# A change to a kernel

A Trainium2 kernel in raw Bass. Each change is traced through the code before it is run; then its result is given, and at the end why.

## The inputs

From the reference program:

~~~python
D_MODEL = 1024
BATCH = 1
SEQ = 512
DEPTH = 1
D_MIX = D_MODEL
CONV_CH = D_MIX // 2
CONV_GROUPS = 8
CONV_K = 3
ATT_HEADS = 8
ATT_W = D_MIX - CONV_CH
HEAD_DIM = ATT_W // ATT_HEADS
Q_BLOCK = 128
PROJ_COLS = 3 * CONV_CH + 3 * ATT_W + ATT_HEADS
PEER_HEADS = 8
N_KEYS = 128
N_EXPERTS = N_KEYS * N_KEYS
PEER_TOPK = 16
D_KEY = 256
TOKEN_CHUNK = 128
EPS = 1e-6
kernel_name = "hymba_conv_fox_peer_adaln_block"
_drawn_inputs = setup_inputs
def setup_inputs(seed: int = 0) -> dict:
    key = jax.random.key(seed)
    ks = jax.random.split(key, 17)
    nrm = jax.random.normal
    f32 = jnp.float32
    return {
        "x": nrm(ks[0], (BATCH, SEQ, D_MODEL), f32),
        "c": nrm(ks[1], (BATCH, D_MODEL), f32),
        "w_ada": nrm(ks[2], (DEPTH, D_MODEL, 6 * D_MODEL), f32) * (0.5 * D_MODEL ** -0.5),
        "b_ada": 0.01 * nrm(ks[3], (DEPTH, 6 * D_MODEL), f32),
        "norm1_g": 1.0 + 0.02 * nrm(ks[4], (DEPTH, D_MODEL), f32),
        "w_in": nrm(ks[5], (DEPTH, D_MODEL, PROJ_COLS), f32) * D_MODEL ** -0.5,
        "b_fgate": jax.random.uniform(ks[6], (DEPTH, ATT_HEADS), f32, 1.0, 4.0),
        "conv_w": nrm(ks[7], (DEPTH, CONV_K, CONV_CH), f32) * CONV_K ** -0.5,
        "q_norm_g": 1.0 + 0.02 * nrm(ks[8], (DEPTH, HEAD_DIM), f32),
        "k_norm_g": 1.0 + 0.02 * nrm(ks[9], (DEPTH, HEAD_DIM), f32),
        "w_out": nrm(ks[10], (DEPTH, D_MIX, D_MODEL), f32) * D_MIX ** -0.5,
        "norm2_g": 1.0 + 0.02 * nrm(ks[11], (DEPTH, D_MODEL), f32),
        "w_peer_q": nrm(ks[12], (DEPTH, D_MODEL, PEER_HEADS * D_KEY), f32) * D_MODEL ** -0.5,
        "sub_keys_1": nrm(ks[13], (DEPTH, N_KEYS, D_KEY // 2), f32) * (D_KEY // 2) ** -0.5,
        "sub_keys_2": nrm(ks[14], (DEPTH, N_KEYS, D_KEY // 2), f32) * (D_KEY // 2) ** -0.5,
        "expert_u": nrm(ks[15], (DEPTH, N_EXPERTS, D_MODEL), f32) * D_MODEL ** -0.5,
        "expert_v": nrm(ks[16], (DEPTH, N_EXPERTS, D_MODEL), f32) * 0.5,
    }
def setup_inputs(seed=0):
    import zlib
    import numpy as np
    out = dict(_drawn_inputs(seed))
    spreads = {}
    factors = {'b_ada': 3.659,
     'norm1_g': 4.715,
     'q_norm_g': 64.0,
     'k_norm_g': 64.0,
     'norm2_g': 39.632,
     'b_fgate': 16.799}
    for name, (base, spread) in spreads.items():
        noise = np.random.default_rng([zlib.crc32(name.encode()), seed]).standard_normal(out[name].shape)
        drawn = base * np.exp(spread * noise) if base else spread * noise
        out[name] = __import__('jax').numpy.asarray(drawn.astype(out[name].dtype))
    for name, factor in factors.items():
        out[name] = (out[name] * factor).astype(out[name].dtype)
    return out
~~~

## The kernel

This version passes the check below. Parts that the changes do not touch are left out, as marked.

~~~python
from contextlib import ExitStack
import concourse.bass as bass
from concourse import mybir
F32 = mybir.dt.float32
F32R = mybir.dt.float32r
BF16 = mybir.dt.bfloat16
U32 = mybir.dt.uint32
ALU = mybir.AluOpType
ACT = mybir.ActivationFunctionType
AX = mybir.AxisListType
P = 128
D = 1024
T = 512
DK = D // P
TT = T // P
HEADS = 8
HD = 64
CT = 4
TOPK = 16
NK = 128
PH = 8
EPS = 1e-6
LOWEST = -3.0e38
MASKED = -1.0e30
RING = 4
C_V, C_Q, C_CONV, C_OUT, C_PEER, C_U, C_E = 0, 4, 12, 24, 32, 48, 176
ADA = 48
ADA_LATE = 32
ADA_RING = 2
TOK_GROUP = 8
TOK_BLOCK = 32
GROUP = 4
U_A1, U_A2, U_B, U_C = 4, 52, 56, 120
B_BODY = 8
SM_C, SM_BADA, SM_G1, SM_G2, SM_CW, SM_GQ, SM_GK, SM_BF = 0, 8, 56, 64, 72, 84, 85, 86
SM_N = SM_BF + 1
def build(nc, x_t, small, w_fg, sub_keys, w_ada, w_front, out_t):
    gelu_dram = nc.dram_tensor("gelu_spill", (NK, P, T), F32).ap()
    gate_dram = nc.dram_tensor("gate_spill", (T // TOK_BLOCK, P, NK * TOK_BLOCK), F32).ap()
    with ExitStack() as ctx:
        def sb(name, shape, dt):
            return ctx.enter_context(nc.sbuf_tensor(name, shape, dt))
        def sem(name):
            return ctx.enter_context(nc.semaphore(name))
        raw = sb("raw", [P, RING, D], F32)
        whi = sb("whi", [P, RING, D], F32R)
        wlo = sb("wlo", [P, RING, D], F32R)
        xt = sb("xt", [P, DK, T], F32)
        ahi = sb("ahi", [P, DK, T], F32R)
        alo = sb("alo", [P, DK, T], F32R)
        sm = sb("sm", [P, SM_N], F32)
        mod = sb("mod", [P, ADA], F32)
        gs = sb("gs", [P, 2, DK], F32)
        silu = sb("silu", [P, 3, DK], F32)
        gqs = sb("gqs", [P, 1], F32)
        eps = sb("eps", [P, 1], F32)
        keys = sb("keys", [P, 2, NK], F32)
        ident = sb("ident", [P, P], F32)
# ... lines 59 to 66 left out
        def at(name, kib, shape, dt):
            n = 4 if dt != BF16 else 2
            for d in shape[1:]:
                n *= d
            assert area + kib * 1024 + n <= nc.sbuf_usable_end, (name, area, kib, n, nc.sbuf_usable_end)
            return nc.alloc_sbuf_tensor_at(name, shape, dt, offset=int(area + kib * 1024))
        ada1 = at("ada1", 0, [P, 2 * DK, D], F32)
        adasum1 = at("adasum1", 66, [P, 2, 2, D // 2], F32)
# ... lines 75 to 82 left out
        vt = at("vt", 48, [P, TT, T], F32)
        probs = [[at(f"probs{b}_{q}", 56 + 5 * b + q * (q + 1) / 4, [P, (q + 1) * P], F32) for q in range(TT)]
                 for b in range(2)]
        probs_t = [at(f"probs_t{k}", 66 + (0, 2, 3.5, 4.5)[k], [P, T - k * P], F32) for k in range(TT)]
        decay = at("decay", 71, [P, 2, T], F32)
        pick = at("pick", 75, [HEADS, HEADS * P], F32)
        zbuf = at("zbuf", 79, [P, T + 2], F32)
        neg_f = at("neg_f", 81.25, [HEADS, T], F32)
        sq = at("sq", 85.25, [P, 2, T], F32)
        sqsum = at("sqsum", 89.25, [P, T], F32)
        std = at("std", 91.25, [P, 2, T], F32)
        rstd = at("rstd", 95.25, [P, T], F32)
        hraw = at("hraw", 97.25, [P, 2, T], F32)
        ada2 = at("ada2", 83.25, [P, ADA_RING, D], F32)
        adasum2 = at("adasum2", 91.25, [P, D], F32)
        yconv = at("yconv", 95.25, [P, T], F32)
        cgate = at("cgate", 97.25, [P, T], F32)
        taps = at("taps", 99.25, [P, T], F32)
        pq = at("pq", 64, [P, 2, T], F32)
        scores = at("scores", 22, [P, TT, 2 * PH * NK], F32)
        picked = at("picked", 8, [P, 3, T], F32)
        slots = at("slots", 14, [P, 2, T], F32)
        gate_hi = at("gate_hi", 18, [P, T], F32R)
# ... lines 106 to 131 left out
        ps = ctx.enter_context(nc.psum_tensor("ps", [P, 8, 512], F32))
# ... lines 133 to 146 left out
        ada2_in = [sem(f"ada2_in{k}") for k in range(ADA_RING)]
        ada2_used = sem("ada2_used")
        adasum_done = sem("adasum_done")
        mod_ready = sem("mod_ready")
        sq_ready = sem("sq_ready")
        sq_summed = sem("sq_summed")
        sq_added = sem("sq_added")
        ss_ready = sem("ss_ready")
        eps_ready = sem("eps_ready")
        std_ready = sem("std_ready")
        hraw_ready = sem("hraw_ready")
        ahi_ready = sem("ahi_ready")
# ... lines 159 to 211 left out
        stored = sem("stored")
        def sh(part, k):
            return mod[:, part * DK + k:part * DK + k + 1]
        before, twice = 2, (2, 5)
        def step_chunks(h):
            first = before + h + sum(h > k for k in twice)
            return [first] + ([first + 1] if h in twice else [])
        def chunks_to_take(h):
            return [before - 1] if h == 0 else step_chunks(h - 1)
        def conv_bank(n):
            return (6, 5)[n] if n < before else n % 2
        def conv_taken(n):
            return ((cgate_ready, z_ready, yconv_ready)[n % 3], n // 3 + 1)
        def group_gates(s, half):
            t0 = s % GROUP * TOK_GROUP + half * 4
            return gblock[:, s // GROUP, :].rearrange("p (i t) -> p t i", t=TOK_BLOCK)[:, t0:t0 + 4, :]
        def group_sums(part, half):
            both = ps[:, 2 * half:2 * half + 2, :].rearrange("p b (t n) -> p (b t) n", n=2 * NK)
            return both[:, :, part * NK:(part + 1) * NK]
        block = ctx.enter_context(nc.Block())
        @block.sync
        def _(sp):
            def load(c, slot, lo_before):
                if lo_before is not None:
                    sp.wait_ge(lo_ready, lo_before)
                sp.dma_start(raw[:, slot, :], w_front[c]).then_inc(raw_loaded[slot], 16)
            def load_front(c):
                load(c, c % RING, c - RING + 1 if c >= RING else None)
            sp.dma_start(sm[:, :], small).then_inc(small_in, 16)
            sp.dma_start(xt[:, :, :], x_t).then_inc(x_in, 16)
            def ada_rows(k, part):
                return w_ada[k * P:(k + 1) * P, part * D:(part + 1) * D]
            for half in range(2):
                for k in range(DK):
                    rows = w_ada[k * P:(k + 1) * P, 0:2 * D].rearrange("p (s c) -> p s c", s=2)
                    sp.dma_start(ada1[:, half * DK + k, :].rearrange("p (s c) -> p s c", s=2),
                                 rows[:, :, half * D // 2:(half + 1) * D // 2]).then_inc(ada1_in[half * DK + k], 16)
                    if half and k == DK // 2:
                        load_front(2)
                if half == 0:
                    load_front(0)
                    load_front(1)
            load_front(3)
            sp.wait_ge(ada1_summed, 2)
            sp.dma_start(wfg[:, :], w_fg).then_inc(wfg_in, 16)
            sp.dma_start(keys[:, :, :], sub_keys).then_inc(keys_in, 16)
            for c in range(RING, C_CONV + before + RING):
                load_front(c)
            sp.wait_ge(qk_ready, 2 * CT)
            def ada_load(a):
                if a >= ADA_RING:
                    sp.wait_ge(ada2_used, a - ADA_RING + 1)
                sp.dma_start(ada2[:, a % ADA_RING, :], ada_rows(a % DK, 2 + a // DK)).then_inc(ada2_in[a % ADA_RING], 16)
            for h in range(HEADS):
                ada_load(4 * h)
                ada_load(4 * h + 1)
                for n in step_chunks(h):
                    load_front(C_CONV + n + RING)
                ada_load(4 * h + 2)
                ada_load(4 * h + 3)
            for c in range(C_OUT + RING, C_U + 7):
                load_front(c)
            def u_step(e, q, s):
                load(C_U + 7 + e, (s + 3) % RING, C_U + 4 + e)
                sp.wait_ge(gelu_done, e + 3)
                sp.dma_start(gelu_dram[e], gout[:, s, :]).then_inc(gelu_stored[s], 16)
            def gate_store(b, buf):
                sp.wait_ge(scat_added, 8 * b + 10)
                sp.dma_start(gate_dram[b], gblock[:, buf, :]).then_inc(gate_stored[buf], 16)
            with sp.Fori(0, U_B // RING) as i:
                for s in range(RING):
                    u_step(i * RING + s, i, s)
            with sp.Fori(0, (U_C - U_B) // B_BODY) as i:
                for s in range(B_BODY):
                    u_step(i * B_BODY + (U_B + s), i * 2 + (U_B + s) // RING, s % RING)
                    if s % RING == RING - 1:
                        gate_store(i * 2 + s // RING, s // RING)
            def gin_load(e, s):
                sp.dma_start(gin[:, s, :], gelu_dram[e]).then_inc(gin_in[s], 16)
            def gate_load(g, buf):
                sp.dma_start(gates[:, buf, :, :],
                             gate_dram.rearrange("b p n -> p b n")[:, :, bass.ts(g, GROUP * TOK_BLOCK)])\
                  .then_inc(gate_in[buf], 16)
            for b in range(2):
                sp.wait_ge(gate_stored[b], 16 * (T // TOK_BLOCK // 2 + 1))
            for b in range(2):
                gate_load(b, b)
            for s in range(RING):
                sp.wait_ge(gelu_stored[s], 32)
                gin_load(s, s)
            for e in range(U_C, NK):
                u_step(e, e // RING, e % RING)
            for s in range(RING):
                sp.wait_ge(gelu_stored[s], 16 * (NK // RING + 1))
            def v_step(e, s, chunk=True, ahead=True, group=None):
                if chunk:
                    load(C_E + 7 + e, (s + 3) % RING, C_E + 4 + e)
                if group is not None:
                    sp.wait_ge(prod_ready, e)
                    gate_load(group, (s // GROUP + 1) % 2)
                if ahead:
                    sp.wait_ge(prod_ready, e + 1)
                    gin_load(e + RING, s % RING)
            for e in range(8):
# ... lines 316 to 322 left out
            for j in range(DK):
                sp.wait_ge(out_ready, j + 1)
                sp.dma_start(out_t[j * P:(j + 1) * P, :], xt[:, j, :]).then_inc(stored, 16)
            sp.wait_ge(stored, 16 * DK)
        @block.gpsimd
        def _(pool):
# ... lines 329 to 346 left out
            for b in range(P // HD):
                part = slice(b * HD, (b + 1) * HD)
                pool.wait_ge(consts, 11 + b)
                g.memset(head_ones[part, part], 1.0).then_inc(consts, 1)
            def lo_part(c, s):
                pool.wait_ge(hi_ready, c + 1)
                g.tensor_tensor(wlo[:, s, :], raw[:, s, :], whi[:, s, :].bitcast(F32), ALU.subtract)\
                 .then_inc(lo_ready, 1)
# ... lines 355 to 364 left out
        def _(act):
            a = nc.scalar
            def split(c, slot, loads, used):
                act.wait_ge(raw_loaded[slot], 16 * loads)
                if used is not None:
                    act.wait_ge(chunk_used, used)
                a.activation(whi[:, slot, :], raw[:, slot, :], ACT.Copy).then_inc(hi_ready, 1)
            def split_front(c):
                split(c, c % RING, c // RING + 1, c - RING + 1 if c >= RING else None)
            act.sem_inc(gelu_done, 2)
            act.sem_inc(scat_added, 2)
            for s in range(RING):
                act.sem_inc(gelu_stored[s], 16)
            for b in range(2):
                act.sem_inc(gate_stored[b], 16)
            act.wait_ge(small_in, 16)
            a.activation(silu[:, 0, :], sm[:, SM_C:SM_C + DK], ACT.Exp, scale=-1.0).then_inc(exp_c, 1)
            def square(slot, k):
                a.activation(sq[:, slot, :], xt[:, k, :], ACT.Square).then_inc(sq_ready, 1)
            def norm_root(n, bank):
                act.wait_ge(ss_ready, n + 1)
                a.activation(std[:, 0, :], ps[:, bank, :], ACT.Sqrt, bias=eps[:, :], scale=1.0 / D)\
                 .then_inc(std_ready, 1)
            def modulated_hi(n, k, part):
                act.wait_ge(hraw_ready, n * DK + k + 1)
                a.activation(ahi[:, k, :], hraw[:, k % 2, :], ACT.Identity, bias=sh(part, k)).then_inc(ahi_ready, 1)
            act.wait_ge(x_in, 16)
            for k in range(DK):
                if k >= 2:
                    act.wait_ge(sq_summed, k - 1)
                square(k % 2, k)
            act.wait_ge(eps_ready, 1)
            norm_root(0, 6)
            split_front(0)
            split_front(1)
            for k in range(DK):
                if k >= DK // 2 and k % 2 == 0:
                    split_front(k // 2)
                modulated_hi(0, k, 0)
            act.wait_ge(wfg_in, 16)
            a.activation(wfg_hi[:, :], wfg[:, :], ACT.Copy).then_inc(wfg_hi_ready, 1)
            for c in range(C_V + 1, C_Q):
# ... lines 407 to 412 left out
            act.wait_ge(fg_ln, 1)
            a.activation(fz[:, 4, :], fz[:, 3, :], ACT.Ln, bias=1.0).then_inc(fg_ln, 1)
            def head_root(i):
                act.wait_ge(qss_ready, i + 1)
                if i >= 2:
                    act.wait_ge(qk_ready, i - 1)
                a.activation(std[:, i % 2, :], ps[:, 3 + i % 2, :], ACT.Sqrt, bias=eps[:, :], scale=1.0 / HD)\
                 .then_inc(qstd_ready, 1)
            for i in range(2 * CT):
                split_front(C_Q + i + 3)
                act.wait_ge(chunk_used, C_Q + i + 1)
                if i >= 2:
                    act.wait_ge(qss_ready, i - 1)
                a.activation(sq[:, i % 2, :], ps[:, i % 3, :], ACT.Square).then_inc(qsq_ready, 1)
                if i >= 1:
                    head_root(i - 1)
            def decay_take(h):
                act.wait_ge(decay_done, h + 1)
                a.activation(decay[:, h % 2, :], ps[:, 3, :], ACT.Copy).then_inc(decay_ready, 1)
            def conv_part(n):
                act.wait_ge(chunk_used, C_CONV + n + 1)
                i = n // 3
                if n % 3 == 0:
                    if i >= 1:
                        act.wait_ge(z_ready, i)
                    a.activation(cgate[:, :], ps[:, conv_bank(n), :], ACT.Copy).then_inc(cgate_ready, 1)
                elif n % 3 == 2:
                    act.wait_ge(yconv_ready, i + 1)
                    a.activation(yhi[:, i, :], yconv[:, :], ACT.Copy).then_inc(yconv_hi, 1)
# ... lines 442 to 447 left out
            for h in range(HEADS + 1):
# ... lines 449 to 456 left out
                if h < HEADS:
                    act.wait_ge(max_ready, h + 1)
                    for q in range(TT):
                        pr = probs[h % 2][q]
                        a.activation(pr[:, :], pr[:, :], ACT.Exp, bias=stat[:, h % 2, 1, q:q + 1],
                                     accum_out=stat[:, h % 2, 2, q:q + 1]).then_inc(exp_ready, 1)
                for n in chunks_to_take(h):
# ... lines 464 to 468 left out
                        split_front(C_CONV + n + 3)
                if h >= 2 and h % 2 == 0:
                    act.wait_ge(pv_done, h)
                    a.activation(yhi[:, CT + h // 2 - 1, :], ps[:, 6, :], ACT.Copy).then_inc(att_hi, 1)
            for j in range(DK):
                split_front(C_OUT + j + 3)
                act.wait_ge(x_updated, j + 1)
                if j >= 2:
                    act.wait_ge(sq_added, j - 1)
                square(j % 2, j)
            norm_root(1, 2)
            for k in range(DK):
                modulated_hi(1, k, 3)
            for c in range(2 * PH):
                split_front(C_PEER + c + 3)
                act.wait_ge(chunk_used, C_PEER + c + 1)
                if c >= 2:
                    act.wait_ge(scores_done, c - 1)
                a.activation(pq[:, c % 2, :], ps[:, c % 2, :], ACT.Copy).then_inc(pq_taken, 1)
            def u_step(e, q, s):
                split(None, (s + 3) % RING, q + (C_U // RING + 1 + (s >= 1)), e + C_U)
                act.wait_ge(chunk_used, e + (C_U + 1))
                act.wait_ge(gelu_stored[s], 16 * (q + 1))
                a.activation(gout[:, s, :], ps[:, 6 + s % 2, :], ACT.Gelu).then_inc(gelu_done, 1)
# ... lines 493 to 502 left out
            def take_scatter(g, s):
                for half in range(2):
                    act.wait_ge(scat_done, g * 2 + (half + 5))
                    a.activation(group_gates(s, half), group_sums(0, half), ACT.Copy).then_inc(scat_hi_taken, 1)
# ... lines 507 to 515 left out
            def prod_hi(e, s, used):
                act.wait_ge(prod_ready, e + 1)
                if used:
                    act.wait_ge(chunk_used, e + (C_E - RING + 1))
                a.activation(phi[:, s % RING, :], prod[:, s % 2, :], ACT.Copy).then_inc(phi_ready, 1)
            def v_step(e, q, s, chunk=True, ahead=True):
                if chunk:
                    split(None, (s + 3) % RING, q + (C_E // RING + 1 + (s % RING >= 1)), e + C_E)
                if ahead:
                    prod_hi(e + 2, s + 2, True)
# ... lines 526 to 534 left out
        def _(dve):
            v = nc.vector
            v.memset(eps[:, :], EPS).then_inc(eps_ready, 1)
            dve.wait_ge(exp_c, 1)
            v.tensor_scalar_add(silu[:, 1, :], silu[:, 0, :], 1.0)
            dve.drain()
            v.reciprocal(silu[:, 2, :], silu[:, 1, :])
            v.tensor_scalar(gqs[:, :], sm[:, SM_GQ:SM_GQ + 1], float(HD) ** -0.5, None, ALU.mult)
            dve.drain()
            v.tensor_tensor(silu[:, 0, :], sm[:, SM_C:SM_C + DK], silu[:, 2, :], ALU.mult).then_inc(silu_ready, 1)
            def add_square(k):
                dve.wait_ge(sq_ready, DK + k + 1)
                if k == 0:
                    v.tensor_copy(sqsum[:, :], sq[:, 0, :]).then_inc(sq_added, 1)
                else:
                    dve.drain()
                    v.tensor_tensor(sqsum[:, :], sqsum[:, :], sq[:, k % 2, :], ALU.add).then_inc(sq_added, 1)
            def norm_reciprocal(n):
                dve.wait_ge(std_ready, n + 1)
                v.reciprocal(rstd[:, :], std[:, 0, :])
            def make_hraw(n, k):
                if k >= 2:
                    dve.wait_ge(alo_ready, n * DK + k - 1)
                v.scalar_tensor_tensor(hraw[:, k % 2, :], xt[:, k, :], gs[:, n, k:k + 1], rstd[:, :],
                                       ALU.mult, ALU.mult).then_inc(hraw_ready, 1)
            def make_alo(n, k, part):
                dve.wait_ge(ahi_ready, n * DK + k + 1)
                v.scalar_tensor_tensor(alo[:, k, :], hraw[:, k % 2, :], sh(part, k), ahi[:, k, :].bitcast(F32),
                                       ALU.add, ALU.subtract).then_inc(alo_ready, 1)
            def modulated(n, part, first, beyond):
                for k in range(first, beyond + 1):
                    if k < beyond:
                        make_hraw(n, k)
                    if k > first:
                        make_alo(n, k - 1, part)
            def ada_term(total, k, tile, ready):
                if k == 0:
                    ins = v.tensor_scalar(total, tile, silu[:, 0, 0:1], None, ALU.mult)
                else:
                    ins = v.scalar_tensor_tensor(total, tile, silu[:, 0, k:k + 1], total, ALU.mult, ALU.add)
                if ready is not None:
                    ins.then_inc(ready, 1)
            def take_mod(first, n):
                v.tensor_tensor(mod[:, first:first + n], ps[:, 7, first:first + n],
                                sm[:, SM_BADA + first:SM_BADA + first + n], ALU.add).then_inc(mod_ready, 1)
            def first_ada(half, k):
                dve.wait_ge(ada1_in[half * DK + k], 16)
                dve.drain()
                ada_term(adasum1[:, half, :, :].rearrange("p s c -> p (s c)"), k, ada1[:, half * DK + k, :],
                         ada1_summed if k == DK - 1 else None)
            def first_mod(half):
                def columns(x):
                    return x.rearrange("p (s k) -> p s k", s=2)[:, :, half * DK // 2:(half + 1) * DK // 2]
                dve.wait_ge(ada1_done, half + 1)
                v.tensor_tensor(columns(mod[:, 0:2 * DK]), columns(ps[:, 7, 0:2 * DK]),
                                columns(sm[:, SM_BADA:SM_BADA + 2 * DK]), ALU.add).then_inc(mod_ready, 1)
                dve.drain()
                k0 = half * DK // 2
                v.scalar_tensor_tensor(gs[:, 0, k0:k0 + DK // 2], mod[:, DK + k0:DK + k0 + DK // 2], 1.0,
                                       sm[:, SM_G1 + k0:SM_G1 + k0 + DK // 2], ALU.add, ALU.mult)
                dve.drain()
            for k in range(DK):
# ... lines 597 to 608 left out
            dve.wait_ge(fg_done, 1)
            v.tensor_scalar(fz[:, 0, :], ps[0:HEADS, 5, :], sm[0:HEADS, SM_BF:SM_BF + 1], None, ALU.add)
            dve.drain()
            v.tensor_scalar(fz[:, 1, :], fz[:, 0, :], -1.0, None, ALU.mult)
# ... lines 613 to 645 left out
            def conv_lo(n):
                i = n // 3
                if n % 3 == 2:
                    dve.wait_ge(yconv_hi, i + 1)
                    v.tensor_tensor(ylo[:, i, :], yconv[:, :], yhi[:, i, :].bitcast(F32), ALU.subtract)\
                     .then_inc(yconv_lo, 1)
            def ada_late(tiles):
                for a in tiles:
                    if a % DK == 0 and a >= DK:
                        dve.wait_ge(adasum_done, a // DK)
                    dve.wait_ge(ada2_in[a % ADA_RING], 16 * (a // ADA_RING + 1))
                    dve.drain()
                    ada_term(adasum2[:, :], a % DK, ada2[:, a % ADA_RING, :], ada2_used)
            def heads_lo(pair):
                k = CT + pair
                dve.wait_ge(att_hi, pair + 1)
                v.tensor_tensor(ylo[:, k, :], ps[:, 6, :], yhi[:, k, :].bitcast(F32), ALU.subtract)\
                 .then_inc(att_lo, 1)
            for h in range(HEADS + 1):
                b = h % 2
                if h < HEADS:
# ... lines 667 to 669 left out
                    for q in range(TT):
                        n = (q + 1) * P
                        dve.wait_ge(logits_done, 4 * h + q + 1)
                        v.tensor_tensor_reduce(out=probs[b][q][:, :], in0=ps[:, 2 + q % 2, 0:n], in1=decay[:, b, 0:n],
                                               scale=1.0, scalar=LOWEST, op0=ALU.add, op1=ALU.max,
                                               accum_out=stat[:, b, 0, q:q + 1]).then_inc(logits_taken, 1)
                    dve.drain()
# ... lines 677 to 681 left out
                if h < HEADS:
                    dve.wait_ge(exp_ready, 4 * h + 4)
                    v.reciprocal(stat[:, b, 3, :], stat[:, b, 2, :])
                    dve.drain()
                    for q in range(TT):
                        last = v.tensor_scalar(probs[b][q][:, :], probs[b][q][:, :], stat[:, b, 3, q:q + 1], None,
                                               ALU.mult)
                    last.then_inc(probs_ready, 1)
                for n in chunks_to_take(h):
                    conv_lo(n)
                if h < HEADS:
                    ada_late(range(4 * h, 4 * h + 4))
            heads_lo(CT - 1)
            dve.wait_ge(adasum_done, 3)
            take_mod(2 * DK, 3 * DK)
            dve.drain()
            v.scalar_tensor_tensor(gs[:, 1, :], mod[:, 4 * DK:5 * DK], 1.0, sm[:, SM_G2:SM_G2 + DK],
                                   ALU.add, ALU.mult)
            for j in range(DK):
                dve.wait_ge(chunk_used, C_OUT + j + 1)
                v.scalar_tensor_tensor(xt[:, j, :], ps[:, j % 2, :], sh(2, j), xt[:, j, :], ALU.mult, ALU.add)\
                 .then_inc(x_updated, 1)
                if j >= 1:
                    add_square(j - 1)
            add_square(DK - 1)
            norm_reciprocal(1)
            dve.drain()
            modulated(1, 3, 0, DK)
            dve.wait_ge(adasum_done, 4)
            take_mod(5 * DK, DK)
            for c in range(2 * PH):
                dve.wait_ge(scores_done, c + 1)
                v.tensor_copy(scores[:, :, c * NK:(c + 1) * NK],
                              ps[:, 2 + c % 2, :].rearrange("p (t n) -> p t n", n=NK)).then_inc(scores_taken, 1)
            dve.drain()
            values = top_v[:, :, :].rearrange("p (h s) a -> p h s a", s=2)
            index_f = top_if[:, :, :].rearrange("p (h s) a -> p h s a", s=2)
            with dve.Fori(0, TT) as t:
                v.tensor_copy(sc_a[:, :, :].rearrange("p c n -> p (c n)"), scores[:, t, :])
                dve.drain()
                for c in range(2 * PH):
                    v.max(top_v[:, c, 0:8], sc_a[:, c, :])
                dve.drain()
                for c in range(2 * PH):
# ... lines 726 to 728 left out
                for c in range(2 * PH):
                    v.max(top_v[:, c, 8:16], sc_b[:, c, :])
                dve.drain()
                for c in range(2 * PH):
                    v.max_index(top_i[:, c, 8:16], top_v[:, c, 8:16], sc_b[:, c, :])
                v.tensor_tensor(cand[:, :, :].rearrange("p h (a b) -> p h a b", b=TOPK),
                                values[:, :, 0, :].unsqueeze(3).to_broadcast([P, PH, TOPK, TOPK]),
                                values[:, :, 1, :].unsqueeze(2).to_broadcast([P, PH, TOPK, TOPK]), ALU.add)
                dve.drain()
                v.tensor_copy(top_if[:, :, :], top_i[:, :, :])
                for h in range(PH):
                    v.max(best[:, h, 0:8], cand[:, h, :])
                dve.drain()
                for h in range(PH):
# ... lines 743 to 787 left out
            def take_tokens(i):
                dve.drain()
                v.tensor_copy(first_tok[:, :], slots[:, 0, bass.ts(i, body_tokens)])
                v.tensor_copy(tok[:, 0, :], slots[:, 1, bass.ts(i, body_tokens)])
                v.tensor_copy(tok[:, 1, :], gate_hi[:, bass.ts(i, body_tokens)].bitcast(F32))
                v.tensor_copy(tok[:, 2, :], gate_lo[:, bass.ts(i, body_tokens)].bitcast(F32))
                dve.drain()
# ... lines 795 to 807 left out
            def add_lo(g, s):
                for half in range(2):
                    dve.wait_ge(scat_hi_taken, g * 2 + (half + 1))
                    v.tensor_tensor(group_gates(s, half), group_gates(s, half), group_sums(1, half), ALU.add)\
                     .then_inc(scat_added, 1)
            def scatter_steps(i, final=False):
                for s in range(B_BODY):
                    if s + 1 < B_BODY:
                        make_onehots(i * B_BODY + (s + 1), s + 1)
                    elif not final:
                        take_tokens(i + 1)
                        make_onehots(i * B_BODY + B_BODY, 0)
                    add_lo(i * B_BODY + s, s)
# ... lines 821 to 827 left out
            def make_prod(e, q, s):
                dve.wait_ge(gin_in[s % RING], 16 * (q + 1))
                if e is not None:
                    dve.wait_ge(plo_ready, e - 1)
                t0 = s % GROUP * TOK_BLOCK
                v.tensor_tensor(prod[:, s % 2, :].rearrange("p (b t) -> p b t", t=TOK_BLOCK),
                                gin[:, s % RING, :].rearrange("p (b t) -> p b t", t=TOK_BLOCK),
                                gates[:, s // GROUP, :, t0:t0 + TOK_BLOCK], ALU.mult).then_inc(prod_ready, 1)
            def gates_landed(q8, s):
                if s % GROUP == 0:
                    dve.wait_ge(gate_in[s // GROUP], 16 * (q8 + 1))
            def prod_lo(e, s):
                dve.wait_ge(phi_ready, e + 1)
                v.tensor_tensor(plo[:, s % RING, :], prod[:, s % 2, :], phi[:, s % RING, :].bitcast(F32),
                                ALU.subtract).then_inc(plo_ready, 1)
# ... lines 843 to 863 left out
        def _(pe):
            mm = nc.tensor.matmul
            pe.sem_inc(scat_done, 4)
            def column(k):
                return slice(k * P, (k + 1) * P)
            def product(out, pairs):
                for n, ((shi, slo), (mhi, mlo)) in enumerate(pairs):
                    mm(out, shi, mhi, start=n == 0, stop=False)
                    mm(out, shi, mlo, start=False, stop=False)
                    last = mm(out, slo, mhi, start=False, stop=n == len(pairs) - 1)
                return last
            def weights(slot, k):
                return whi[:, slot, column(k)], wlo[:, slot, column(k)]
            def project(c, out, hi, lo):
                pe.wait_ge(lo_ready, c + 1)
                product(out, [(weights(c % RING, k), (hi[:, k, :], lo[:, k, :])) for k in range(DK)])\
                    .then_inc(chunk_used, 1)
            def project_as_ready(chunks, outs, hi, lo, waits):
                for n, (k, wait) in enumerate(waits):
                    pe.wait_ge(*wait)
                    for c, out in zip(chunks, outs):
                        if n == 0:
                            pe.wait_ge(lo_ready, c + 1)
                        wh, wl = weights(c % RING, k)
                        mm(out, wh, hi[:, k, :], start=n == 0, stop=False)
                        mm(out, wh, lo[:, k, :], start=False, stop=False)
                        last = mm(out, wl, hi[:, k, :], start=False, stop=n == DK - 1)
                        if n == DK - 1:
                            last.then_inc(chunk_used, 1)
            def modulation(total, first):
                for k in range(total.shape[-1] // P):
                    n = first + k
                    last = mm(ps[:, 7, n:n + 1], total[:, column(k)], ones[:, 0:1], start=True, stop=True)
                return last
            def first_modulation(half):
                pe.wait_ge(ada1_summed, half + 1)
                for part in range(2):
                    last = modulation(adasum1[:, half, part, :], part * DK + half * DK // 2)
                last.then_inc(ada1_done, 1)
            pe.wait_ge(consts, 13)
            for k in range(DK):
                pe.wait_ge(sq_ready, k + 1)
                last = mm(ps[:, 6, :], ones[:, :], sq[:, k % 2, :], start=k == 0, stop=k == DK - 1)
                last.then_inc(sq_summed, 1)
            pe.wait_ge(sq_summed, DK)
            pe.sem_inc(ss_ready, 1)
            first_modulation(0)
            for c in range(C_V, C_Q):
                pe.wait_ge(lo_ready, c + 1)
                for half in range(2):
# ... lines 914 to 916 left out
                    for t in range(TT):
                        first, final = k == 0, k == DK - 1
                        mm(ps[:, t, :], ahi[:, k, column(t)], wh, start=first, stop=False)
                        mm(ps[:, t, :], ahi[:, k, column(t)], wl, start=False, stop=False)
                        last = mm(ps[:, t, :], alo[:, k, column(t)], wh, start=False, stop=final)
                last.then_inc(chunk_used, 1)
                if c == C_V + 1:
                    first_modulation(1)
            pe.wait_ge(wfg_lo_ready, 1)
            product(ps[:, 5, :], [((wfg_hi[:, column(k)], wfg_lo[:, column(k)]), (ahi[:, k, :], alo[:, k, :]))
                                  for k in range(DK)]).then_inc(fg_done, 1)
            def head_squares(i):
                pe.wait_ge(qsq_ready, i + 1)
                mm(ps[:, 3 + i % 2, :], head_ones[:, :], sq[:, i % 2, :], start=True, stop=True)\
                    .then_inc(qss_ready, 1)
# ... lines 932 to 941 left out
            def decay_row(h):
                if h >= 1:
                    pe.wait_ge(logits_taken, 4 * h)
                mm(ps[:, 3, :], pick[:, column(h)], neg_f[:, :], start=True, stop=True).then_inc(decay_done, 1)
            def logits(h, q):
                n, half = (q + 1) * P, slice(h % 2 * HD, (h % 2 + 1) * HD)
                if 4 * h + q >= 2:
                    pe.wait_ge(logits_taken, 4 * h + q - 1)
                if q == 1:
                    pe.wait_ge(decay_ready, h + 1)
                mm(ps[:, 2 + q % 2, 0:n], qn[half, h // 2, column(q)], kn[half, h // 2, 0:n], start=True, stop=False)
                mm(ps[:, 2 + q % 2, column(q)], identb[:, :], maskb[:, :], start=False, stop=True)\
                    .then_inc(logits_done, 1)
            def probs_transposed(h, k):
                pe.wait_ge(probs_ready, h + 1)
                if 4 * h + k >= 2:
                    pe.wait_ge(pt_taken, 4 * h + k - 1)
                for q in range(k, TT):
                    last = nc.tensor.transpose(ps[:, 4 + k % 2, column(q)], probs[h % 2][q][:, column(k)], ident[:, :])
                last.then_inc(pt_done, 1)
            def weighted_values(h):
                half = slice(h % 2 * HD, (h % 2 + 1) * HD)
                if h % 2 == 0 and h >= 2:
                    pe.wait_ge(att_lo, h // 2)
                pe.wait_ge(pt_taken, 4 * h + 4)
                for k in range(TT):
                    last = mm(ps[half, 6, k * P:T], vt[:, k, h * HD:(h + 1) * HD], probs_t[k][:, :],
                              start=k == 0, stop=k == TT - 1)
                last.then_inc(pv_done, 1)
            def conv_chunk(n):
                if n >= before + 2:
                    pe.wait_ge(*conv_taken(n - 2))
                project(C_CONV + n, ps[:, conv_bank(n), :], ahi, alo)
            pe.wait_ge(neg_f_ready, 1)
            conv_chunk(0)
# ... lines 977 to 981 left out
            for h in range(HEADS + 1):
                for pair in range(2):
                    if h < HEADS:
                        logits(h, 2 * pair)
                        logits(h, 2 * pair + 1)
                    if h == 1 and pair == 0:
                        for n in range(before):
                            pe.wait_ge(*conv_taken(n))
                    if h >= 1:
                        probs_transposed(h - 1, 2 * pair)
                        probs_transposed(h - 1, 2 * pair + 1)
                if h in (2, 4, 6):
                    pe.wait_ge(ada2_used, 4 * h)
                    modulation(adasum2, (1 + h // 2) * DK).then_inc(adasum_done, 1)
                if h < HEADS:
                    conv_chunk(step_chunks(h)[0])
                if h + 1 < HEADS:
                    decay_row(h + 1)
                if h >= 1:
                    weighted_values(h - 1)
                if h < HEADS:
                    for n in step_chunks(h)[1:]:
                        conv_chunk(n)
            project_as_ready([C_OUT], [ps[:, 0, :]], yhi, ylo,
                             [(CT + k, (att_lo, k + 1)) for k in range(CT - 1)]
                             + [(k, (yconv_lo, k + 1)) for k in range(CT)] + [(DK - 1, (att_lo, CT))])
            for j in range(1, DK):
                if j >= 2:
                    pe.wait_ge(x_updated, j - 1)
                project(C_OUT + j, ps[:, j % 2, :], yhi, ylo)
            pe.wait_ge(ada2_used, ADA_LATE)
            modulation(adasum2, 5 * DK).then_inc(adasum_done, 1)
            pe.wait_ge(sq_added, DK)
            mm(ps[:, 2, :], ones[:, :], sqsum[:, :], start=True, stop=True).then_inc(ss_ready, 1)
            def key_scores(c):
                pe.wait_ge(pq_taken, c + 1)
                if c >= 2:
                    pe.wait_ge(scores_taken, c - 1)
                for t in range(TT):
                    last = mm(ps[:, 2 + c % 2, column(t)], pq[:, c % 2, column(t)], keys[:, c % 2, :],
                              start=True, stop=True)
                last.then_inc(scores_done, 1)
            pe.wait_ge(keys_in, 16)
            project_as_ready([C_PEER, C_PEER + 1], [ps[:, 0, :], ps[:, 1, :]], ahi, alo,
                             [(k, (alo_ready, DK + k + 1)) for k in range(DK)])
            key_scores(0)
            for c in range(2, 2 * PH):
                pe.wait_ge(pq_taken, c - 1)
                project(C_PEER + c, ps[:, c % 2, :], ahi, alo)
                key_scores(c - 1)
            key_scores(2 * PH - 1)
            pe.wait_ge(mod_ready, 4)
            def u_tile(e, s):
                pe.wait_ge(gelu_done, e + 1)
                pe.wait_ge(lo_ready, e + (C_U + 1))
                product(ps[:, 6 + s % 2, :], [(weights(s % RING, k), (ahi[:, k, :], alo[:, k, :])) for k in range(DK)])\
                    .then_inc(chunk_used, 1)
            def scatter(g, s):
                pe.wait_ge(onehot_ready, g + 1)
                for k in range(TOK_GROUP):
                    o = onehot[:, s % 2, k, :]
                    if k % 4 == 0:
                        pe.wait_ge(scat_added, g * 2 + (k // 4 + 1))
                    last = mm(ps[:, k // 2, k % 2 * 2 * NK:(k % 2 + 1) * 2 * NK], o[:, 0:NK], o[:, NK:3 * NK],
                              start=True, stop=True)
                    if k % 4 == 3:
                        last.then_inc(scat_done, 1)
# ... lines 1049 to 1064 left out
            with pe.Fori(U_C // RING, NK // RING) as i:
                for s in range(RING):
                    u_tile(i * RING + s, s)
            def v_tile(e, s, first=False, final=False):
                pe.wait_ge(plo_ready, e + 1)
                pe.wait_ge(lo_ready, e + (C_E + 1))
# ... lines 1071 to 1090 left out
def kernel(x, c, w_ada, b_ada, norm1_g, w_in, b_fgate, conv_w, q_norm_g, k_norm_g,
# ... lines 1092 to 1094 left out
    from concourse.bass_utils import run_bass_kernel_spmd
    def tiles(w):
        n = w.shape[1] // P
        return w.reshape(DK, P, n, P).transpose(2, 1, 0, 3).reshape(n, P, D)
    def features(w):
        return w.reshape(-1, P).T
# ... lines 1101 to 1109 left out
    small = np.concatenate([
        features(c[0]), features(b_ada[0]), features(norm1_g[0]), features(norm2_g[0]),
        conv_w[0].reshape(3, CT, P).transpose(2, 1, 0).reshape(P, 3 * CT),
        np.tile(q_norm_g[0], P // HD)[:, None], np.tile(k_norm_g[0], P // HD)[:, None],
# ... lines 1114 to 1124 left out
    aps = [nc.dram_tensor(n, a.shape, F32, kind="ExternalInput").ap() for n, a in arrays.items()]
    out_t = nc.dram_tensor("out_t", (D, T), F32, kind="ExternalOutput").ap()
# ... lines 1127 to 1130 left out
~~~

## The check

Each version is built for the chip and then run in the instruction-level simulator with its race detector on. The run must end, and the outputs must be finite and agree with the reference within bounds. A version can fail by a data race, a semaphore race, a deadlock, NaN or inf, wrong values, a read of memory that it has not written, or a refusal by the build. The simulator fills memory that was never written with NaN and refuses most reads of bytes that still belong to an earlier tile.

## Change 1, to the kernel above

~~~diff
--- before.py
+++ after.py
@@ -25,7 +25,9 @@
 RING = 4
 C_V, C_Q, C_CONV, C_OUT, C_PEER, C_U, C_E = 0, 4, 12, 24, 32, 48, 176
 ADA = 48
-ADA_LATE = 32
+LATE_PARTS = (2, 4, 5, 3)
+HEAD_TILES = (3, 3, 2, 3, 3, 2, 4, 4)
+OUT_TILES = (2, 2, 1, 1, 1, 1, 0, 0)
 ADA_RING = 2
 TOK_GROUP = 8
 TOK_BLOCK = 32
@@ -89,10 +91,14 @@
         zbuf = at("zbuf", 79, [P, T + 2], F32)
         neg_f = at("neg_f", 81.25, [HEADS, T], F32)
         sq = at("sq", 85.25, [P, 2, T], F32)
-        sqsum = at("sqsum", 89.25, [P, T], F32)
         std = at("std", 91.25, [P, 2, T], F32)
         rstd = at("rstd", 95.25, [P, T], F32)
         hraw = at("hraw", 97.25, [P, 2, T], F32)
+        sq2 = at("sq2", 56, [P, 2, T], F32)
+        sqsum = at("sqsum", 60, [P, T], F32)
+        std2 = at("std2", 62, [P, T], F32)
+        rstd2 = at("rstd2", 68, [P, T], F32)
+        hraw2 = at("hraw2", 70, [P, 2, T], F32)
         ada2 = at("ada2", 83.25, [P, ADA_RING, D], F32)
         adasum2 = at("adasum2", 91.25, [P, D], F32)
         yconv = at("yconv", 95.25, [P, T], F32)
@@ -218,6 +224,11 @@
             return [first] + ([first + 1] if h in twice else [])
         def chunks_to_take(h):
             return [before - 1] if h == 0 else step_chunks(h - 1)
+        def head_tiles(h):
+            return range(sum(HEAD_TILES[:h]), sum(HEAD_TILES[:h + 1]))
+        def out_tiles(j):
+            first = sum(HEAD_TILES) + sum(OUT_TILES[:j])
+            return range(first, first + OUT_TILES[j])
         def conv_bank(n):
             return (6, 5)[n] if n < before else n % 2
         def conv_taken(n):
@@ -261,15 +272,21 @@
             def ada_load(a):
                 if a >= ADA_RING:
                     sp.wait_ge(ada2_used, a - ADA_RING + 1)
-                sp.dma_start(ada2[:, a % ADA_RING, :], ada_rows(a % DK, 2 + a // DK)).then_inc(ada2_in[a % ADA_RING], 16)
+                sp.dma_start(ada2[:, a % ADA_RING, :], ada_rows(a % DK, LATE_PARTS[a // DK]))\
+                  .then_inc(ada2_in[a % ADA_RING], 16)
             for h in range(HEADS):
-                ada_load(4 * h)
-                ada_load(4 * h + 1)
+                tiles = head_tiles(h)
+                for a in tiles[:ADA_RING]:
+                    ada_load(a)
                 for n in step_chunks(h):
                     load_front(C_CONV + n + RING)
-                ada_load(4 * h + 2)
-                ada_load(4 * h + 3)
-            for c in range(C_OUT + RING, C_U + 7):
+                for a in tiles[ADA_RING:]:
+                    ada_load(a)
+            for j in range(DK):
+                for a in out_tiles(j):
+                    ada_load(a)
+                load_front(C_OUT + RING + j)
+            for c in range(C_OUT + RING + DK, C_U + 7):
                 load_front(c)
             def u_step(e, q, s):
                 load(C_U + 7 + e, (s + 3) % RING, C_U + 4 + e)
@@ -379,22 +396,21 @@
                 act.sem_inc(gate_stored[b], 16)
             act.wait_ge(small_in, 16)
             a.activation(silu[:, 0, :], sm[:, SM_C:SM_C + DK], ACT.Exp, scale=-1.0).then_inc(exp_c, 1)
-            def square(slot, k):
-                a.activation(sq[:, slot, :], xt[:, k, :], ACT.Square).then_inc(sq_ready, 1)
-            def norm_root(n, bank):
+            def square(out, k):
+                a.activation(out, xt[:, k, :], ACT.Square).then_inc(sq_ready, 1)
+            def norm_root(n, out, bank):
                 act.wait_ge(ss_ready, n + 1)
-                a.activation(std[:, 0, :], ps[:, bank, :], ACT.Sqrt, bias=eps[:, :], scale=1.0 / D)\
-                 .then_inc(std_ready, 1)
+                a.activation(out, ps[:, bank, :], ACT.Sqrt, bias=eps[:, :], scale=1.0 / D).then_inc(std_ready, 1)
             def modulated_hi(n, k, part):
                 act.wait_ge(hraw_ready, n * DK + k + 1)
-                a.activation(ahi[:, k, :], hraw[:, k % 2, :], ACT.Identity, bias=sh(part, k)).then_inc(ahi_ready, 1)
+                a.activation(ahi[:, k, :], (hraw, hraw2)[n][:, k % 2, :], ACT.Identity, bias=sh(part, k)).then_inc(ahi_ready, 1)
             act.wait_ge(x_in, 16)
             for k in range(DK):
                 if k >= 2:
                     act.wait_ge(sq_summed, k - 1)
-                square(k % 2, k)
+                square(sq[:, k % 2, :], k)
             act.wait_ge(eps_ready, 1)
-            norm_root(0, 6)
+            norm_root(0, std[:, 0, :], 6)
             split_front(0)
             split_front(1)
             for k in range(DK):
@@ -475,8 +491,8 @@
                 act.wait_ge(x_updated, j + 1)
                 if j >= 2:
                     act.wait_ge(sq_added, j - 1)
-                square(j % 2, j)
-            norm_root(1, 2)
+                square(sq2[:, j % 2, :], j)
+            norm_root(1, std2[:, :], 2)
             for k in range(DK):
                 modulated_hi(1, k, 3)
             for c in range(2 * PH):
@@ -545,21 +561,23 @@
             def add_square(k):
                 dve.wait_ge(sq_ready, DK + k + 1)
                 if k == 0:
-                    v.tensor_copy(sqsum[:, :], sq[:, 0, :]).then_inc(sq_added, 1)
+                    v.tensor_copy(sqsum[:, :], sq2[:, 0, :]).then_inc(sq_added, 1)
                 else:
                     dve.drain()
-                    v.tensor_tensor(sqsum[:, :], sqsum[:, :], sq[:, k % 2, :], ALU.add).then_inc(sq_added, 1)
+                    v.tensor_tensor(sqsum[:, :], sqsum[:, :], sq2[:, k % 2, :], ALU.add).then_inc(sq_added, 1)
             def norm_reciprocal(n):
                 dve.wait_ge(std_ready, n + 1)
-                v.reciprocal(rstd[:, :], std[:, 0, :])
+                v.reciprocal((rstd, rstd2)[n][:, :], (std[:, 0, :], std2[:, :])[n])
             def make_hraw(n, k):
                 if k >= 2:
                     dve.wait_ge(alo_ready, n * DK + k - 1)
-                v.scalar_tensor_tensor(hraw[:, k % 2, :], xt[:, k, :], gs[:, n, k:k + 1], rstd[:, :],
+                v.scalar_tensor_tensor((hraw, hraw2)[n][:, k % 2, :], xt[:, k, :], gs[:, n, k:k + 1],
+                                       (rstd, rstd2)[n][:, :],
                                        ALU.mult, ALU.mult).then_inc(hraw_ready, 1)
             def make_alo(n, k, part):
                 dve.wait_ge(ahi_ready, n * DK + k + 1)
-                v.scalar_tensor_tensor(alo[:, k, :], hraw[:, k % 2, :], sh(part, k), ahi[:, k, :].bitcast(F32),
+                v.scalar_tensor_tensor(alo[:, k, :], (hraw, hraw2)[n][:, k % 2, :], sh(part, k),
+                                       ahi[:, k, :].bitcast(F32),
                                        ALU.add, ALU.subtract).then_inc(alo_ready, 1)
             def modulated(n, part, first, beyond):
                 for k in range(first, beyond + 1):
@@ -574,9 +592,11 @@
                     ins = v.scalar_tensor_tensor(total, tile, silu[:, 0, k:k + 1], total, ALU.mult, ALU.add)
                 if ready is not None:
                     ins.then_inc(ready, 1)
-            def take_mod(first, n):
-                v.tensor_tensor(mod[:, first:first + n], ps[:, 7, first:first + n],
-                                sm[:, SM_BADA + first:SM_BADA + first + n], ALU.add).then_inc(mod_ready, 1)
+            def take_mod(n):
+                first = LATE_PARTS[n] * DK
+                dve.wait_ge(adasum_done, max(n + 1, 3))
+                v.tensor_tensor(mod[:, first:first + DK], ps[:, 7, first:first + DK],
+                                sm[:, SM_BADA + first:SM_BADA + first + DK], ALU.add).then_inc(mod_ready, 1)
             def first_ada(half, k):
                 dve.wait_ge(ada1_in[half * DK + k], 16)
                 dve.drain()
@@ -690,10 +710,10 @@
                 for n in chunks_to_take(h):
                     conv_lo(n)
                 if h < HEADS:
-                    ada_late(range(4 * h, 4 * h + 4))
+                    ada_late(head_tiles(h))
             heads_lo(CT - 1)
-            dve.wait_ge(adasum_done, 3)
-            take_mod(2 * DK, 3 * DK)
+            for n in range(3):
+                take_mod(n)
             dve.drain()
             v.scalar_tensor_tensor(gs[:, 1, :], mod[:, 4 * DK:5 * DK], 1.0, sm[:, SM_G2:SM_G2 + DK],
                                    ALU.add, ALU.mult)
@@ -703,12 +723,12 @@
                  .then_inc(x_updated, 1)
                 if j >= 1:
                     add_square(j - 1)
+                ada_late(out_tiles(j))
             add_square(DK - 1)
+            take_mod(3)
             norm_reciprocal(1)
             dve.drain()
             modulated(1, 3, 0, DK)
-            dve.wait_ge(adasum_done, 4)
-            take_mod(5 * DK, DK)
             for c in range(2 * PH):
                 dve.wait_ge(scores_done, c + 1)
                 v.tensor_copy(scores[:, :, c * NK:(c + 1) * NK],
@@ -895,6 +915,9 @@
                     n = first + k
                     last = mm(ps[:, 7, n:n + 1], total[:, column(k)], ones[:, 0:1], start=True, stop=True)
                 return last
+            def late_modulation(n):
+                pe.wait_ge(ada2_used, (n + 1) * DK)
+                modulation(adasum2, LATE_PARTS[n] * DK).then_inc(adasum_done, 1)
             def first_modulation(half):
                 pe.wait_ge(ada1_summed, half + 1)
                 for part in range(2):
@@ -990,9 +1013,8 @@
                     if h >= 1:
                         probs_transposed(h - 1, 2 * pair)
                         probs_transposed(h - 1, 2 * pair + 1)
-                if h in (2, 4, 6):
-                    pe.wait_ge(ada2_used, 4 * h)
-                    modulation(adasum2, (1 + h // 2) * DK).then_inc(adasum_done, 1)
+                if h in (3, 6):
+                    late_modulation(h // 3 - 1)
                 if h < HEADS:
                     conv_chunk(step_chunks(h)[0])
                 if h + 1 < HEADS:
@@ -1002,6 +1024,7 @@
                 if h < HEADS:
                     for n in step_chunks(h)[1:]:
                         conv_chunk(n)
+            late_modulation(2)
             project_as_ready([C_OUT], [ps[:, 0, :]], yhi, ylo,
                              [(CT + k, (att_lo, k + 1)) for k in range(CT - 1)]
                              + [(k, (yconv_lo, k + 1)) for k in range(CT)] + [(DK - 1, (att_lo, CT))])
@@ -1009,8 +1032,8 @@
                 if j >= 2:
                     pe.wait_ge(x_updated, j - 1)
                 project(C_OUT + j, ps[:, j % 2, :], yhi, ylo)
-            pe.wait_ge(ada2_used, ADA_LATE)
-            modulation(adasum2, 5 * DK).then_inc(adasum_done, 1)
+            pe.wait_ge(mod_ready, 5)
+            late_modulation(3)
             pe.wait_ge(sq_added, DK)
             mm(ps[:, 2, :], ones[:, :], sqsum[:, :], start=True, stop=True).then_inc(ss_ready, 1)
             def key_scores(c):
@@ -1030,7 +1053,7 @@
                 project(C_PEER + c, ps[:, c % 2, :], ahi, alo)
                 key_scores(c - 1)
             key_scores(2 * PH - 1)
-            pe.wait_ge(mod_ready, 4)
+            pe.wait_ge(mod_ready, 6)
             def u_tile(e, s):
                 pe.wait_ge(gelu_done, e + 1)
                 pe.wait_ge(lo_ready, e + (C_U + 1))
~~~

### Trace

1. The hunks in order.
   - Constants: `LATE_PARTS`, `HEAD_TILES`, `OUT_TILES` replace `ADA_LATE`.
   - Buffers: `sqsum` moves from 89.25 to 60 KiB. `sq2`, `std2`, `rstd2`, `hraw2` are added at 56, 62, 68, 70.
   - Helpers `head_tiles` and `out_tiles`.
   - SP: late ada loads are spread over heads and output steps, and a `load_front` loop is split.
   - ACT: `square`, `norm_root`, `modulated_hi` take the second set of buffers for norm 2.
   - DVE: the same buffers; `take_mod(n)` works part by part; `ada_late(out_tiles(j))` is added in the output loop; `take_mod(3)` moves before `norm_reciprocal(1)`.
   - PE: `late_modulation` at h=3, h=6, after the heads and after the output projections, the last behind `mod_ready` 5; the U phase waits for `mod_ready` 6. Bank 7 and semaphores `ada2_used`, `adasum_done`, `mod_ready` are touched.

2. Tile counts. `HEAD_TILES` sums to 3+3+2+3+3+2+4+4 = 24, and `OUT_TILES` to 8, so 32 in all. Part n owns tiles 8n to 8n+7. Tiles 0-7 end with h=2, 8-15 with h=5, 16-23 with h=7, 24-31 with j=5. The load uses `LATE_PARTS[a // DK]`, the matmul writes columns at `LATE_PARTS[n] * DK`, and `take_mod` reads the same. The four parts land at columns 16, 32, 40 and 24 of 48: every late part once.

3. Does PE wait for tiles DVE has yet to reach? At h=3, `late_modulation(0)` needs `ada2_used` 8, met by the end of DVE's iteration 2. That iteration needs logits of head 2 and conv chunks of `step_chunks(1)`, issued by PE before h=3. DVE's tile 8, in iteration 3, waits for `adasum_done` 1, which PE posts after logits(3), before its h=3 conv chunk. At h=6 the counts are 16 and 2, of the same form. After the loop PE needs 24, all from iteration 7. Tile 24 at j=0 waits for `adasum_done` 3, already posted before `project_as_ready`. No cycle.

4. SP order in the heads. Load a waits for `ada2_used` at least a-1. For h=1, tiles 3 and 4 need 2 and 3, both from iteration 0; then chunk 19 loads; tile 5 needs 4, the first tile of iteration 1. For h=2, tiles 6 and 7 need 5 and 6, and no third load exists. For h=7, tiles 20, 21 need 19, 20; tiles 22, 23 need 21, 22. The weights needed for a head's later work are never behind a tile of that same head beyond what iteration h-1 consumes.

5. SP order in the output steps. j=0: tiles 24, 25 need 23, 24, from iteration 7; then chunk 28. j=1: tiles 26, 27 need 25, 26, the two tiles DVE uses at j=0; then chunk 29. j=2: tile 28 needs 27 (DVE j=1). j=3: tile 29 needs 28 (j=1). j=4: tile 30 needs 29 (j=2). j=5: tile 31 needs 30 (j=3). j=7 loads chunk 35, and the next loop starts at 24+4+8 = 36, so no chunk is lost or doubled. DVE at step j needs chunk 24+j, whereas SP stands at chunk 28+j or beyond by DVE step j-1. ACT's `split_front(C_OUT + j + 3)` needs chunk 27+j, loaded by SP step j-1 on tiles used by DVE j-2. ACT reaches square j after it, and DVE waits for square j only at j+1. This closes.

6. Slot reuse of `ada2`. Tile a+2 is written only after use count a+1, meaning tile a was consumed; each slot's `ada2_in` therefore never has two DMAs in flight. The Trainium skill warns, on its DMA page, that two in-flight DMAs sharing a semaphore can fill each other's count; this wait avoids that. Target 16*(a//2+1) for a=31 is 256, sixteen loads in slot 1.

7. Could extended `ada2` life clash? It spans 83.25-91.25 KiB, and `adasum2` 91.25-95.25. Old `sq` (85.25-89.25), `sqsum` (89.25) and `std` (91.25) lie there; norm 2 now uses `sq2`, the moved `sqsum` and `std2`. `add_square`, `norm_root(1)`, `norm_reciprocal`, `make_hraw`, `modulated_hi` and `make_alo` all select the new names for n=1. No printed use of the old set remains in norm 2.

8. New addresses. `sq2` is 56-60, `sqsum` 60-62, `std2` 62-64, `pq` 64-68, `rstd2` 68-70, `hraw2` 70-74: disjoint. Beneath them lie `probs` (56-66), `probs_t` (66-71) and `decay` (71-75); `vt` ends at 56 and `scores` covers 22-54. Can ACT write `sq2` while PE still transposes probs? ACT waits for `x_updated` 1; DVE first waited for `chunk_used` C_OUT+1; that increment is on a matmul after every transpose and `weighted_values(7)`, and the skill's tensor page has matmuls finishing in program order. The exps were awaited by DVE through `exp_ready`. `std2` and `rstd2` come later on the same chain. `decay` was last read by DVE's own logits step, before `hraw2` is written by DVE.

9. Do later users collide with the new set? `hraw2` is reused only after `alo_ready`, incremented by the op following ACT's read. The PEER projections wait for all `alo_ready`, so ACT's `pq` and later tensors follow. Buffers in the unprinted allocation lines, and the DVE top-k ones among them, cannot be placed; nothing printed shows a clash.

10. Bank 7. DVE reads it in take_mod(0..2) after `adasum_done` 3. Might PE write part 3 meanwhile? `mod_ready` has two increments from `first_mod` and three here, and PE waits for 5 first. `take_mod(3)` waits for 4; PE's next write of bank 7, `u_tile`, is behind `mod_ready` 6 = 2+4. Each matmul is a single group with start and stop; start clears bits, not data, so earlier columns survive.

11. Are modulation values visible in time? `sh(2, j)` and `gs[:, 1]` need parts 2 and 4: taken, then `dve.drain()`. The new `gs` write precedes its first read by the drains of the output loop. Part 3 is written, `norm_reciprocal(1)` follows, then a drain before `modulated(1, 3, ...)`; ACT's bias read waits for `hraw_ready`, raised after that drain. Part 5 is ready earlier than before.

12. DVE accumulators. Each `ada_term` has a drain ahead; `add_square(k)` drains before re-reading `sqsum`. `take_mod(3)` needs PE's fourth modulation, which needs count 32 from j=5 and project j=7, whose wait is `x_updated` 6. PE waits for `sq_added` 8 only afterwards, and `add_square(7)` precedes `take_mod(3)`. No cycle.

13. Engine rules hold: ACT Square writes SBUF fp32, Sqrt reads PSUM bank 2 as before, DVE adds have one PSUM input. Nothing found leads to a failure. The riskiest new access is ACT's write of `sq2` over `probs`, closed by `act.wait_ge(x_updated, j + 1)` behind `dve.wait_ge(chunk_used, C_OUT + j + 1)`; the remaining doubt is the unprinted allocations. The forecast is a pass.

Verdict before the run: it passes the check (chance of passing: 88 in 100).

### Result

The version passed the check.

## Why change 1 passed

A near version failed with a data race:

~~~text
PsumBankConflict: PSUM bank conflict (core 0): DVE READ(ps) and the earlier PE WRITE(ps) both use PSUM bank 7, partitions 0-31, and nothing orders them: the earlier instruction is PE instruction #840 and engine DVE is only synchronized with PE instructions through #832.
Prior Instruction I-4056 :  PE Matmult out=[dt.float32@ps_set+3631:[[4096, 128], [1, 1]]] in=[dt.float32@ones_set:[[128, 128], [1, 1]], dt.float32@adasum2_86_set+896:[[1024, 128], [1, 128]]] start_tensor_calc=True stop_tensor_calc=True tile_size=(128, 128) tile_position=(0, 0)  update:S[adasum_done]++1
[cut]
~~~

From that version to this one:

~~~diff
--- before.py
+++ after.py
@@ -595,5 +595,5 @@
             def take_mod(n):
                 first = LATE_PARTS[n] * DK
-                dve.wait_ge(adasum_done, n + 1)
+                dve.wait_ge(adasum_done, max(n + 1, 3))
                 v.tensor_tensor(mod[:, first:first + DK], ps[:, 7, first:first + DK],
                                 sm[:, SM_BADA + first:SM_BADA + first + DK], ALU.add).then_inc(mod_ready, 1)
@@ -713,6 +713,6 @@
                     ada_late(head_tiles(h))
             heads_lo(CT - 1)
-            take_mod(0)
-            take_mod(1)
+            for n in range(3):
+                take_mod(n)
             dve.drain()
             v.scalar_tensor_tensor(gs[:, 1, :], mod[:, 4 * DK:5 * DK], 1.0, sm[:, SM_G2:SM_G2 + DK],
@@ -725,5 +725,4 @@
                     add_square(j - 1)
                 ada_late(out_tiles(j))
-            take_mod(2)
             add_square(DK - 1)
             take_mod(3)
@@ -1034,4 +1033,5 @@
                     pe.wait_ge(x_updated, j - 1)
                 project(C_OUT + j, ps[:, j % 2, :], yhi, ylo)
+            pe.wait_ge(mod_ready, 5)
             late_modulation(3)
             pe.wait_ge(sq_added, DK)
~~~

Bank 7 is the tightest place. PE writes modulation columns there while DVE reads earlier parts of the same bank.

In the near version `take_mod(0)` waited for `adasum_done` 1 and `take_mod(1)` for 2. PE, after its last head, runs `late_modulation(2)`, which may still be writing. The message fits: offset 3631 is 7*512 + 47, the last column of part 5, read from `adasum2` at 896, the eighth block, with the `adasum_done` increment. DVE was ordered only through #832, eight matmuls before #840. The reader is not printed; likely it is `take_mod(0)`, otherwise `take_mod(1)`.

Different columns do not help. The message states the checker's rule, bank and partitions; the Trainium skill's PSUM page says the same of bank and quadrant.

Now `dve.wait_ge(adasum_done, max(n + 1, 3))` puts all three reads behind that third increment. The next writes, `late_modulation(3)`, wait for `mod_ready` 5; they also wait for `ada2_used` 32, which DVE reaches after those reads. `take_mod(3)` waits for 4, and `u_tile` for `mod_ready` 6.

On a chip the near version's overlap would risk `PSUM_COLLISION` and wrong data, by the same page (not run).

The trace in hindsight. The forecast was right. Step 10 decided it: it put the reads of bank 7 after `adasum_done` 3 and the fourth part's writes after `mod_ready` 5.

No step's conclusion proved false. Step 3's "PE needs 24, all from iteration 7" is wrong as worded: tiles 16 to 19 are used in iteration 6, and only 20 to 23 in iteration 7; the count of 24 is still met there.

Step 13 ranked `sq2` over `probs` as the riskiest access, while the near run shows that bank 7 was the place that broke; step 10 had closed it all the same. Step 10's "two increments from first_mod" rests on calls in left-out lines, and step 9 left open tensors whose allocations are not printed. The pass settles both for the simulator.

To carry over. When a multi-part PSUM result is taken part by part, check each read against every later matmul group in the same bank and quadrant, because a wait for the part's own count does not order the next part's writes.
